# A change to a kernel

A Trainium2 kernel in raw Bass for eight cores. Each change is traced through the code before it is run; then its result is given, and at the end why.

## The inputs

From the reference program:

~~~python
D_MODEL = 2048
BATCH = 1
SEQ = 256
DEPTH = 1
GRID_W = 64
NA_HEADS = 16
NA_HEAD_DIM = 64
NA_WIDTH = NA_HEADS * NA_HEAD_DIM
NA_WIN_R = 8
NA_WIN_C = 16
GLA_HEADS = 4
GLA_DK = D_MODEL // (2 * GLA_HEADS)
GLA_DV = D_MODEL // GLA_HEADS
GLA_K = GLA_HEADS * GLA_DK
GLA_V = GLA_HEADS * GLA_DV
GLA_GATE_RANK = 16
GLA_TAU = 16.0
GLA_CHUNK = 64
PEER_HEADS = 8
PEER_NKEYS = 128
PEER_N = PEER_NKEYS * PEER_NKEYS
PEER_DKEY = 256
PEER_TOPK = 16
PEER_BLOCK = 128
PLE_DIM = 256
LN_EPS = 1e-5
DEEPNORM_ALPHA = (2.0 * DEPTH) ** 0.25
DEEPNORM_BETA = (8.0 * DEPTH) ** -0.25
IN_SPLITS = (NA_WIDTH, NA_WIDTH, NA_WIDTH, GLA_K, GLA_K, GLA_V, GLA_V, GLA_GATE_RANK, GLA_GATE_RANK, D_MODEL, D_MODEL)
IN_WIDTH = sum(IN_SPLITS)
IN_SPLIT_POINTS = tuple(int(c) for c in np.cumsum(IN_SPLITS)[:-1])
kernel_name = 'hybrid_natten_gla_peer_encoder'
_drawn_inputs = setup_inputs
def setup_inputs(seed: int = 0) -> dict:
    key = jax.random.key(seed)
    ks = jax.random.split(key, 25)
    def nrm(k, shape, scale):
        return jax.random.normal(k, shape, jnp.float32) * scale
    L, D = DEPTH, D_MODEL
    return {
        'x': nrm(ks[0], (BATCH, SEQ, D), 1.0),
        'p': nrm(ks[1], (L, BATCH, SEQ, PLE_DIM), 1.0),
        'ln_emb_g': 1.0 + nrm(ks[2], (D,), 0.02),
        'ln_emb_b': nrm(ks[3], (D,), 0.02),
        'w_in': nrm(ks[4], (L, D, IN_WIDTH), D ** -0.5),
        'b_in': nrm(ks[5], (L, IN_WIDTH), 0.01),
        'na_rpb': nrm(ks[6], (L, NA_HEADS, 2 * NA_WIN_R - 1, 2 * NA_WIN_C - 1), 0.1),
        'gla_gk_up_f': nrm(ks[7], (L, GLA_GATE_RANK, GLA_K), GLA_GATE_RANK ** -0.5),
        'gla_gk_bias_f': nrm(ks[8], (L, GLA_K), 0.01),
        'gla_gk_up_b': nrm(ks[9], (L, GLA_GATE_RANK, GLA_K), GLA_GATE_RANK ** -0.5),
        'gla_gk_bias_b': nrm(ks[10], (L, GLA_K), 0.01),
        'gla_norm_g': 1.0 + nrm(ks[11], (L, GLA_DV), 0.02),
        'w_proj_a': nrm(ks[12], (L, NA_WIDTH, D), NA_WIDTH ** -0.5),
        'w_proj_b': nrm(ks[13], (L, GLA_V, D), GLA_V ** -0.5),
        'w_out': nrm(ks[14], (L, D, D), DEEPNORM_BETA * D ** -0.5),
        'ln_a_g': 1.0 + nrm(ks[15], (L, D), 0.02),
        'ln_a_b': nrm(ks[16], (L, D), 0.02),
        'peer_wq': nrm(ks[17], (L, D, PEER_HEADS * PEER_DKEY), D ** -0.5),
        'peer_sub_keys': nrm(ks[18], (L, PEER_HEADS, 2, PEER_NKEYS, PEER_DKEY // 2), (PEER_DKEY // 2) ** -0.5),
        'peer_u': nrm(ks[19], (L, PEER_N, D), D ** -0.5),
        'peer_v': nrm(ks[20], (L, PEER_N, D), DEEPNORM_BETA),
        'w_ple': nrm(ks[21], (L, PLE_DIM, D), DEEPNORM_BETA * PLE_DIM ** -0.5),
        'w_ple_gate': nrm(ks[22], (L, D, D), D ** -0.5),
        'ln_b_g': 1.0 + nrm(ks[23], (L, D), 0.02),
        'ln_b_b': nrm(ks[24], (L, D), 0.02),
    }
def setup_inputs(seed=0):
    import zlib
    import numpy as np
    out = dict(_drawn_inputs(seed))
    spreads = {}
    factors = {'b_in': 2.969,
     'na_rpb': 2.956,
     'gla_gk_bias_f': 8.0,
     'gla_gk_bias_b': 8.0,
     'gla_norm_g': 3.68,
     'ln_b_g': 2.88,
     'ln_b_b': 2.837}
    for name, (base, spread) in spreads.items():
        noise = np.random.default_rng([zlib.crc32(name.encode()), seed]).standard_normal(out[name].shape)
        drawn = base * np.exp(spread * noise) if base else spread * noise
        out[name] = jnp.asarray(drawn.astype(out[name].dtype))
    for name, factor in factors.items():
        out[name] = (out[name] * factor).astype(out[name].dtype)
    return out
~~~

## The kernel

This version passes the check below. Parts that the changes do not touch are left out, as marked.

~~~python
from contextlib import ExitStack
import concourse.bass as bass
from concourse import mybir
CORES = 8
P = 128
D = 2048
T = 256
OWN = T // CORES
KC = D // P
FOLD = P // OWN
FW = D // FOLD
BLOCKS = T // P
NA_HEADS, NA_DIM, GRID_W, WIN_R, WIN_C = 16, 64, 64, 8, 16
NA_W = NA_HEADS * NA_DIM
GLA_HEADS, DK, DV, RANK, TAU = 4, 256, 512, 16, 16.0
GLA_K = GLA_HEADS * DK
KB = GLA_K // P
PEER_HEADS, NKEYS, TOPK = 8, 128, 16
HP = 2 * PEER_HEADS
SLOTS = PEER_HEADS * TOPK * OWN // P
PLE = 256
EPS = 1e-5
ALPHA = 2.0 ** 0.25
# ... lines 24 to 30 stand in the diff
C_GQ, C_GK = 3 * NA_W, 3 * NA_W + GLA_K
C_GV = C_GK + GLA_K
C_GG = C_GV + D
C_LR = C_GG + D
# ... lines 35 to 37 left out
TILE = D
# ... lines 39 to 42 left out
TILES_OF = {"gq": 8, "nq": 8, "gk": 8, "nk": 8, "nv": 8, "gg": KC, "ga": KC, "gb": KC, "gv": KC, "pa": NA_W // P,
# ... lines 44 to 47 left out
def _stream():
    lights = [(m, k) for m in SPREAD for k in range(TILES_OF[m])]
    heavies = [(m, k) for m in HEAVY for k in range(TILES_OF[m])]
    order, done, share = [], 0, 0
# ... lines 52 to 56 left out
    for at, tile in ((2, ("rank", 0)), (4, ("up", 0)), (8, ("up", 1))):
        order.insert(at, tile)
    return order
STREAM = _stream()
AT = {tile: n for n, tile in enumerate(STREAM)}
DONE = {m: AT[m, n - 1] + 1 for m, n in TILES_OF.items()}
GATHERS = len(STREAM)
ROWS_RING = 6
# ... lines 65 to 72 stand in the diff
         ["pq_t", "key_scores", "b_sum", "b_var"])
SHORT_AT = {name: n for n, name in enumerate(SHORT)}
FOLDED = ["a_g", "a_b", "b_g", "b_b", "norm", "gg", "ga", "gb", "gv", "q"]
K_IDENT = 0
K_GROUP = K_IDENT + P
K_SAME = K_GROUP + P
K_TOKEN = K_SAME + P
K_MASK = K_TOKEN + OWN
# ... lines 81 to 88 stand in the diff
V_NV = V_NK + KB
V_RANK = V_NV + KB
V_COLS = V_RANK + 1
class Line:
    def __init__(self, eng, sem, nop=False):
        self.eng, self.sem, self.n, self.nop = eng, sem, 0, nop
    def step(self, ins):
        self.n += 1
        ins.then_inc(self.sem, 1)
        self.eng.wait_ge(self.sem, self.n)
        if self.nop:
            self.eng.nop(nofuse=True)
def encoder_layer(nc, x_in, consts, vectors, folded, na_bias, w_in, w_rank, decay_up,
# ... lines 102 to 104 left out
    with ExitStack() as ctx:
        def sb(name, cols, dt=F32):
            return ctx.enter_context(nc.sbuf_tensor(name, [P, cols], dt))
        def sem(name):
            return ctx.enter_context(nc.semaphore(name))
        ring = sb("weight_ring", RING * TILE)
        const = sb("constants", K_COLS)
        vec = sb("vector_table", V_COLS)
        fold = sb("folded_tables", 3 * FW)
        xn = sb("x_normed", BLOCKS * D)
        h_t = sb("h_features", KC * T)
        logs = sb("decay_logs", 2 * BLOCKS * GLA_K)
        decay = sb("decays", 2 * KB * DECAY_W)
        k_t = sb("keys_by_feature", KB * T)
        bias = sb("na_bias_table", 4 * NEAR)
        gq = sb("gla_q", DK)
        nq = sb("na_q", 256)
        gq_t = sb("gla_q_t", DK)
        nq_t = sb("na_q_t", 256)
        att = sb("gla_att", BLOCKS * P)
        att_b = sb("gla_att_back", BLOCKS * P)
        rank_t = sb("rank_t", T)
        y_t = sb("na_out_t", KB * OWN)
        row_sums = sb("att_row_sums", P)
        group_sums = sb("att_group_sums", P)
        h_own = sb("h_own", FW)
# ... lines 131 to 162 left out
        na_s = logs[:, 2 * NA_W:2 * NA_W + 4 * NEAR]
        na_pt = logs[:, 3 * NA_W:3 * NA_W + 5 * P]
        key_t = xn[:, 0:HP * NKEYS]
        rows = xn[:, D:2 * D]
# ... lines 167 to 187 left out
        def bank(n, a=0, b=FW, p0=0, p1=P):
            return ps[p0:p1, n * FW + a:n * FW + b]
        ident = const[:, K_IDENT:K_IDENT + P]
# ... lines 191 to 194 left out
        iota_all = const[:, K_IOTA:K_IOTA + P]
        iota_tile = const[:, K_IOTA:K_IOTA + SLOTS]
        place = const[:, K_PLACE:K_PLACE + P]
        def mask(d):
# ... lines 199 to 207 stand in the diff
        def column(at):
            return vec[:, at:at + 1]
        def slot(pos, a=0, b=TILE, p0=0, p1=P):
            s = pos % RING * TILE
            return ring[p0:p1, s + a:s + b]
# ... lines 213 to 221 left out
        landed = [sem(f"tile_landed_{n}") for n in range(RING)]
        gathered = [sem(f"rows_gathered_{n}") for n in range(RING)]
        x_landed = [sem(f"x_landed_{n}") for n in range(2 * BLOCKS)]
        ident_landed, fold_landed, tables_landed, own_landed, keys_landed = (sem(n) for n in (
            "ident_landed", "folded_landed", "tables_landed", "own_landed", "keys_landed"))
        tile_used, hidden_done, rows_used = sem("tile_used"), sem("hidden_done"), sem("rows_used")
        consts_set = sem("consts_set")
        dve_line, act_line, top_line = sem("dve_line"), sem("act_line"), sem("top_line")
        emb_var, emb_std, emb_shift = sem("emb_var"), sem("emb_std"), sem("emb_shift")
        normed = [sem("normed_0"), sem("normed_1")]
# ... lines 232 to 237 stand in the diff
        heavy_act, heavy_dve = sem("all_tokens_taken_act"), sem("all_tokens_taken_dve")
        att_ready, sums_ready, shift_ready = sem("att_ready"), sem("row_sums_ready"), sem("att_shift_ready")
        gg_sig, a_sig, b_sig, rms_done = (sem(n) for n in ("gla_gate_sig", "sig_a_ready", "sig_b_ready", "rms_done"))
        na_max, na_exp, na_probs = sem("na_max"), sem("na_exp"), sem("na_probs")
        gains_done = sem("gains_done")
        merged, ln_square, h2_ready, out_ready = (sem(n) for n in (
            "merged", "ln_square", "h2_ready", "out_ready"))
        ple_sig, rest_ready, gates_shifted, gates_exp = (sem(n) for n in (
            "ple_sig", "residual2_ready", "gates_shifted", "gates_exp"))
        experts_ready, gelu_done, weights_ready = sem("experts_ready"), sem("gelu_done"), sem("expert_weights_ready")
        picks_coded, counted, held_ready, held_turned = (sem(n) for n in (
            "picks_coded", "experts_counted", "experts_held", "held_turned"))
        held_taken, picks_turned, picks_taken, ranked = (sem(n) for n in (
            "held_taken", "picks_turned", "picks_taken", "experts_ranked"))
        ranks_split, looked_up, lookup_taken, placed = (sem(n) for n in (
            "ranks_split", "ranks_looked_up", "lookup_taken", "picks_placed"))
        listed, once_ready, weights_placed, weights_moved = (sem(n) for n in (
            "experts_listed", "experts_once_ready", "weights_placed", "weights_moved"))
        out_stored = sem("out_stored")
        def short_bank(name):
            return 6 + SHORT_AT[name] % 2
        def wait_short(eng, name):
            eng.wait_ge(short_done, SHORT_AT[name] + 1)
        def wait_short_taken(eng, name):
            n = SHORT_AT[name]
            eng.wait_ge(short_taken[n % 2], n // 2 + 1)
# ... lines 264 to 267 left out
        def short_free(pe, name):
            n = SHORT_AT[name]
            emitted.append(name)
            assert len(emitted) == n + 1
            if n >= 2:
                pe.wait_ge(short_taken[n % 2], n // 2)
        block = ctx.enter_context(nc.Block())
        @block.sync
        def _(sp):
            def source(m, k):
                whole = {"pa": w_proj_a, "pb": w_proj_b, "wo": w_out, "wq": peer_wq, "pg": w_ple_gate, "ple": w_ple}
                if m in whole:
                    return slot(AT[m, k]), whole[m][k * P:(k + 1) * P, :]
# ... lines 281 to 288 stand in the diff
                for half in range(2):
                    a = tt * D + half * (D // 2)
                    sp.dma_start(xn[:, a:a + D // 2],
                                 x_in[2 * tt + half]).then_inc(x_landed[2 * tt + half], 16)
            for r in range(4):
                sp.dma_start(fold[32 * r:32 * r + FOLD, :], folded[r]).then_inc(fold_landed, 16)
            for pos, (m, k) in enumerate(STREAM):
                if (m, k) == ("up", 0):
                    sp.dma_start(const[:, K_SAME:K_COLS], consts[:, K_SAME:K_COLS]).then_inc(tables_landed, 16)
                if pos >= RING:
                    sp.wait_ge(tile_used, pos - RING + 1)
                dst, src = source(m, k)
                sp.dma_start(dst, src).then_inc(landed[pos % RING], 16)
# ... lines 302 to 304 left out
        @block.gpsimd
        def _(pool):
            pool.wait_ge(tile_used, AT["gk", 0])
            pool.dma_start(bias[:], na_bias).then_inc(own_landed, 16)
            pool.dma_start(p_own[:], p_t).then_inc(own_landed, 16)
            wait_short(pool, f"att_h{KC // 4 - 1}")
            pool.dma_start(key_t, keys).then_inc(keys_landed, 16)
            pool.wait_ge(experts_ready, 1)
            for n in range(2 * SLOTS):
                g = n % SLOTS
# ... lines 315 to 338 left out
        def _(pe):
            def mm(dst, lhs, rhs, start, stop):
                return pe.matmul(dst, lhs, rhs, start=start, stop=stop, skip_group_check=True)
# ... lines 342 to 344 left out
            def arrive(pos):
                pe.wait_ge(landed[pos % RING], 16 * (pos // RING + 1))
# ... lines 347 to 354 left out
            pe.wait_ge(feat_act, 4)
            pe.wait_ge(feat_dve, 4)
            pe.wait_ge(fold_landed, 16 * 4)
            pe.wait_ge(consts_set, 1)
# ... lines 359 to 366 stand in the diff
                    pe.wait_ge(rank_taken, 1)
                else:
# ... lines 369 to 378 stand in the diff
            def blocks_of(t):
                return lambda c: lambda k: t[:, k % 4 * P + k // 4 * OWN:k % 4 * P + (k // 4 + 1) * OWN]
            def light(m, k, lhs, table):
                pos, b = AT[m, k], LIGHT_BANK[m]
                wide = m not in ("gq", "nq")
                width = FW if wide else FW // 2
# ... lines 385 to 394 left out
                last = k == TILES_OF[m] - 1
                for j in range(per):
                    for c in range(FOLD):
                        a = j * (D // 2) + c * width
# ... lines 399 to 404 stand in the diff
                    n = list(HEAVY).index(m)
                    if n > 0:
                        pe.wait_ge(heavy_act, n)
                        pe.wait_ge(heavy_dve, n)
                    else:
                        pe.wait_ge(z_abs, 2)
                arrive(pos)
                for j in range(2):
                    kk, last = 2 * k + j, k == 7 and j == 1
# ... lines 414 to 429 stand in the diff
                short_free(pe, name)
# ... lines 431 to 448 stand in the diff
                    for kb in range(2):
                        for h in range(GLA_HEADS):
                            a = (d * KB + 2 * h + kb) * DECAY_W
                            ins = mm(bank(b, d * T, (d + 1) * T, OWN * h, OWN * (h + 1)), decay[:, a + T:a + T + OWN],
                                     decay[:, a:a + T], kb == 0, kb == 1)
                ins.then_inc(short_done, 1)
            def att_turned():
                wait_short_taken(pe, "att")
# ... lines 457 to 462 left out
                ins.then_inc(short_done, 1)
# ... lines 464 to 486 left out
            def short_table(job, name):
                short_free(pe, job)
                spread(bank(short_bank(job)), name).then_inc(short_done, 1)
            def na_scores(e):
# ... lines 491 to 493 left out
                wait_short_taken(pe, "nq_t")
# ... lines 495 to 501 left out
                ins.then_inc(short_done, 1)
            def na_turn(jb):
                name = f"na_p{jb}"
                pe.wait_ge(na_probs, 1)
                short_free(pe, name)
                n = short_bank(name)
# ... lines 508 to 518 stand in the diff
                wait_short_taken(pe, "na_p0")
                wait_short_taken(pe, "na_p1")
                pe.wait_ge(heavy_act, 3)
# ... lines 522 to 535 left out
                ins.then_inc(short_done, 1)
# ... lines 537 to 566 left out
            def look_up():
                pe.wait_ge(ranks_split, 1)
                pe.wait_ge(picks_taken, OWN // 4)
                for n in range(OWN // 4):
                    if n >= 3:
                        pe.wait_ge(lookup_taken, n - 2)
                    for t in range(4):
                        dst = bank(1 + n % 3, t * P, (t + 1) * P)
# ... lines 575 to 603 left out
            def key_scores():
# ... lines 605 to 613 left out
                ins.then_inc(short_done, 1)
            def gq_turned():
                wait_light_taken(pe, "gq")
                turn("gq_t", gq, 2)
            def nq_turned():
                wait_light_taken(pe, "nq")
# ... lines 620 to 622 left out
                turn("o_t", tmp, 4)
            def pq_turned():
                wait_light_taken(pe, "wq")
# ... lines 626 to 633 stand in the diff
            after[first].append(gla_att)
            after[first + 1].append(att_turned)
            after[first + 2].append(own_rows)
            after[first + 5].append(att_row_sums)
# ... lines 638 to 640 left out
            first = AT["nk", 7] + 3
# ... lines 642 to 644 left out
            first = AT["nv", 7] + 2
# ... lines 646 to 708 left out
        def _(act):
            line = Line(act, act_line)
            def taken(name, ins):
                ins.then_inc(short_taken[SHORT_AT[name] % 2], 1)
# ... lines 713 to 716 left out
            for tt in range(BLOCKS):
                act.wait_ge(emb_var, tt + 1)
                act.activation(ln_sd[:, 2 * tt:2 * tt + 1], ln_mv[:, 2 * tt + 1:2 * tt + 2], ACT.Sqrt,
                               bias=eps[:]).then_inc(emb_std, 1)
                if tt == 0:
                    act.wait_ge(emb_shift, 1)
                    act.activation(xn[:, 0:D], xn[:, 0:D], ACT.Identity, scale=ln_sd[:, 1:2],
                                   bias=ln_shift[:]).then_inc(normed[0], 1)
            act.wait_ge(ident_landed, 32)
            for g in range(4):
                act.wait_ge(turned, g + 1)
                for c in (4 * g, 4 * g + 1):
                    ins = act.activation(h_t[:, c * T:(c + 1) * T], bank(c // 2, c % 2 * T, (c % 2 + 1) * T), ACT.Identity,
# ... lines 730 to 737 stand in the diff
                act.activation(logs_abs[:, d * half:(d + 1) * half], ps[:, 0:half], ACT.Abs).then_inc(z_abs, 1)
            act.wait_ge(z_abs, 2)
            for d in range(2):
                v = logs_abs[:, d * half:(d + 1) * half]
                ins = act.activation(v, v, ACT.Exp, scale=-1.0)
            line.step(ins)
            for d in range(2):
                v = logs_abs[:, d * half:(d + 1) * half]
                act.activation(v, v, ACT.Ln, bias=1.0).then_inc(log_done, 1)
            def take_light(m, dst, func, scale=1.0, width=FW):
                act.wait_ge(tile_used, DONE[m])
# ... lines 749 to 764 stand in the diff
                    o = fb % 2 * T
                    ins = act.activation(dst[:, fb * step:fb * step + tokens], bank(fb // 2, o, o + tokens),
                                         ACT.Identity, bias=column(at + fb))
                ins.then_inc(heavy_act, 1)
            copy_short("nq_t", nq_t[:], 0, 256)
            take_light("gg", tmp[:], ACT.Sigmoid).then_inc(gg_sig, 1)
# ... lines 771 to 790 left out
            act.wait_ge(tile_used, DONE["nv"])
# ... lines 792 to 809 left out
            act.activation(gate[:], gate[:], ACT.Exp).then_inc(gates_exp, 1)
            for n in range(OWN // 4):
                act.wait_ge(picks_turned, n + 1)
                act.activation(row_t[:, n * FW:(n + 1) * FW], bank(1 + n % 3), ACT.Copy).then_inc(picks_taken, 1)
            act.wait_ge(held_turned, 1)
            act.activation(held_t, bank(0, P, 2 * P), ACT.Copy).then_inc(held_taken, 1)
# ... lines 816 to 822 left out
            act.activation(by_tile[:, 0:16], bank(0).rearrange("p (t g) -> p t g", g=SLOTS), ACT.Copy).then_inc(weights_ready, 1)
# ... lines 824 to 826 left out
        def _(dve):
            line = Line(dve, dve_line)
# ... lines 829 to 834 stand in the diff
                    if q % 2 == 0:
                        dve.wait_ge(x_landed[2 * tt + q // 2], 16)
# ... lines 837 to 842 left out
                if tt == 0:
                    dve.wait_ge(emb_var, 1)
                    dve.scalar_tensor_tensor(out=ln_shift[:], in0=ln_mv[:, 0:1], scalar=-1.0, in1=ln_sd[:, 1:2],
                                             op0=ALU.mult, op1=ALU.mult).then_inc(emb_shift, 1)
                else:
                    dve.wait_ge(emb_var, 2)
                    v = xn[:, tt * D:(tt + 1) * D]
                    dve.tensor_scalar(v, v, ln_mv[:, 2 * tt:2 * tt + 1], ln_sd[:, 2 * tt + 1:2 * tt + 2],
                                      ALU.subtract, ALU.mult).then_inc(normed[1], 1)
            dve.wait_ge(ident_landed, 32)
            for g in range(4):
# ... lines 854 to 857 left out
                ins.then_inc(feat_dve, 1)
            half = BLOCKS * GLA_K
            for d in range(2):
                dve.wait_ge(tile_used, AT["up", d] + 1)
                dve.tensor_scalar(logs[:, d * half:(d + 1) * half], ps[:, 0:half], 0.0, None, ALU.min).then_inc(z_min, 1)
            dve.wait_ge(z_min, 2)
            for d in range(2):
# ... lines 865 to 876 stand in the diff
                dve.wait_ge(tile_used, DONE[m])
                for fb in range(KB // 2, KB):
                    o = fb % 2 * T
# ... lines 880 to 899 left out
            taken("att", dve.tensor_copy(tmp[:], bank(short_bank("att"))))
# ... lines 901 to 912 left out
            taken("h_own", dve.tensor_copy(h_own[:], bank(short_bank("h_own"))))
            wait_short(dve, "row_sums")
            taken("row_sums", dve.tensor_copy(row_sums[:], bank(short_bank("row_sums"), 0, P)))
            wait_short_taken(dve, "row_sums")
            p = folded_table("gv")[0]
            g = slice(p, p + FOLD)
            dve.tensor_tensor(group_sums[g, :], row_sums[g, :], group[g, :], ALU.mult).then_inc(sums_ready, 1)
# ... lines 920 to 933 left out
            take_heavy("nk", V_NK, k_t, T, NEAR)
            dve.wait_ge(own_landed, 16 * 2)
            for e in range(2):
                name, s = f"na_s{e}", slice(2 * e * NEAR, 2 * (e + 1) * NEAR)
                wait_short(dve, name)
                taken(name, dve.tensor_tensor(na_s[:, s], bank(short_bank(name), 0, 2 * NEAR), bias[:, s], ALU.add))
            wait_short_taken(dve, "na_s0")
            wait_short_taken(dve, "na_s1")
            by_head = na_s.rearrange("p (g j) -> p g j", g=4)
            line.step(dve.tensor_reduce(small[:, 16:20], by_head, AX.X, ALU.max))
            dve.tensor_scalar(small[:, 8:12], small[:, 16:20], -1.0, None, ALU.mult).then_inc(na_max, 1)
            dve.wait_ge(na_exp, 1)
            line.step(dve.reciprocal(small[:, 20:24], small[:, 12:16]))
            dve.tensor_tensor(by_head, by_head, small[:, 20:24].unsqueeze(2).to_broadcast([P, 4, NEAR]),
                              ALU.mult).then_inc(na_probs, 1)
# ... lines 949 to 956 left out
            dve.wait_ge(tile_used, DONE["nv"])
            dve.tensor_copy(na_v[:, FW:NA_W + FAR_V], ps[:, FW:NA_W + FAR_V]).then_inc(heavy_dve, 1)
# ... lines 959 to 961 left out
            shift = vec[:, V_NV:V_NV + KB].rearrange("p (c b) -> p b c", b=2).unsqueeze(3).to_broadcast([P, 2, FOLD, OWN])
# ... lines 963 to 1024 left out
            for ab in range(2):
                r = ranks_f[:, ab * 2 * TOPK:(ab + 1) * 2 * TOPK].unsqueeze(2).to_broadcast([P, 2 * TOPK, TOPK])
                top.step(dve.tensor_tensor(matched, r, iota.unsqueeze(1).to_broadcast([P, 2 * TOPK, TOPK]), ALU.is_equal))
                for hh in range(2):
                    at = (2 * hh + ab) * TOPK
# ... lines 1030 to 1067 left out
            def take_ranks(n):
# ... lines 1069 to 1071 left out
                for t in range(4):
                    at = 4 * n + t
# ... lines 1074 to 1084 left out
            tiles = by_token(tile_of, 2 * SLOTS)
# ... lines 1086 to 1138 left out
            ins = dve.scalar_tensor_tensor(out=cur[:], in0=rest[:], scalar=1.0, in1=bank(LIGHT_BANK["y"]),
                                           op0=ALU.mult, op1=ALU.add, accum_out=small[:, 0:1])
            light_out("y", ins)
# ... lines 1142 to 1159 stand in the diff
    c[:, K_SAME:K_SAME + P] = p % OWN == q % OWN
    c[:, K_GROUP:K_GROUP + P] = p % 32 == q // OWN
    c[:, K_TOKEN:K_TOKEN + OWN] = p % OWN == np.arange(OWN)[None]
    c[:, K_IOTA:K_IOTA + P] = q
    k = np.arange(P)
# ... lines 1165 to 1199 stand in the diff
              "gg": b[C_GG:C_GG + D], "ga": b[C_GA:C_GA + D], "gb": b[C_GB:C_GB + D], "gv": b[C_GV:C_GV + D], "q": q}
    folded = np.zeros((4, FOLD, 3 * FW), b.dtype)
    for n, name in enumerate(FOLDED):
        folded[n % 4, :, n // 4 * FW:(n // 4 + 1) * FW] = tables[name].reshape(FOLD, FW)
    tiles = []
    for m, at in IN_COLS.items():
# ... lines 1206 to 1224 stand in the diff
    dr = kr[None] - qr[:, None] + WIN_R - 1
# ... lines 1226 to 1232 stand in the diff
    import numpy as np
    import concourse.bacc as bacc
    from concourse.bass_utils import run_bass_kernel_spmd
# ... lines 1236 to 1238 left out
    nc = bacc.Bacc("TRN2", target_bir_lowering=False, num_devices=CORES)
    args = {n: nc.dram_tensor(n, v.shape, mybir.dt.from_np(v.dtype), kind="ExternalInput").ap()
            for n, v in maps[0].items()}
# ... lines 1242 to 1246 stand in the diff
~~~

## The check

Each version is built for the chip and then run in the instruction-level simulator with its race detector on. The run must end, and the outputs must be finite and agree with the reference within bounds. A version can fail by a data race, a semaphore race, a deadlock, NaN or inf, wrong values, a read of memory that it has not written, or a refusal by the build. The simulator fills memory that was never written with NaN and refuses most reads of bytes that still belong to an earlier tile. The race detector takes semaphore waits and drains, with what follows from them, as order. Queue order serves between TensorE's matmuls and transposes, except in the row-tile case below; on another engine it does not order a compute instruction's write after an earlier compute instruction's read, whatever the distance. It also counts as data races, when nothing orders them, two engines on one PSUM bank and 32-partition quadrant, reads included; two matmuls from different row tiles of one tiling mode into one bank and quadrant; and two Pool instructions in which different Q7 cores both read or both write the same 16 partitions, the cores being counted from each operand's start partition. A wait on an engine's compute instruction covers its earlier compute instructions. Most reads of SBUF or PSUM bytes last written under another tensor's name are refused, padding included.

## Change 1, to the kernel above

~~~diff
--- before.py
+++ after.py
@@ -24,7 +24,8 @@
 LOWEST = -3.0e38
 MASKED = -1.0e30
 DECAY_W = T + OWN
-NEAR = T // GRID_W * (OWN + WIN_C // 2)
+NEAR_COLS = OWN + WIN_C // 2
+NEAR = T // GRID_W * NEAR_COLS
 FAR = NEAR - P
 FAR_V = NA_W // FOLD
 C_NQ, C_NK, C_NV = 0, NA_W, 2 * NA_W
@@ -65,8 +66,7 @@
 LIGHT = SPREAD + LATE + ("y",)
 LIGHT_AT = {m: n for n, m in enumerate(LIGHT)}
 LIGHT_BANK = {m: 4 + n % 2 for n, m in enumerate(LIGHT)}
-SHORT = ([f"decay{n}" for n in range(2 * KB)] +
-         ["gq_t", "nq_t", "att", "att_t", "h_own", "row_sums"] +
+SHORT = (["gq_t", "nq_t", "att", "att_t", "h_own", "row_sums"] +
          [f"att_h{n}" for n in range(KC // 4)] +
          ["norm", "na_s0", "na_s1", "na_p0", "na_p1", "o_t", "na_out", "na_out_t", "m_t", "a_sum", "a_var", "h2_t"] +
          [f"rows{n}" for n in range(FOLD)] +
@@ -81,8 +81,7 @@
 K_IOTA = K_MASK + 2 * BLOCKS * OWN
 K_PLACE = K_IOTA + P
 K_PART = K_PLACE + P
-K_SUMS = K_PART + 1
-K_COLS = K_SUMS + BLOCKS * 2 * DECAY_W
+K_COLS = K_PART + 1
 V_GAIN, V_SHIFT = 0, KC
 V_GK = 2 * KC
 V_NK = V_GK + KB
@@ -199,9 +198,10 @@
             a = K_MASK + d * BLOCKS * OWN
             m = const[:, a:a + BLOCKS * OWN].rearrange("p (j i) -> p j i", j=BLOCKS)
             return m.unsqueeze(2).to_broadcast([P, BLOCKS, GLA_HEADS, OWN])
-        def decay_sums(tb, d):
-            a = K_SUMS + (tb * 2 + d) * DECAY_W
-            return const[:, a:a + DECAY_W]
+        def decay_by_block(d):
+            return decay[:, d * KB * DECAY_W:(d + 1) * KB * DECAY_W].rearrange("p (f c) -> p f c", c=DECAY_W)
+        def scanned_by_block(d):
+            return logs[:, d * KB * T:(d + 1) * KB * T].rearrange("p (f t) -> p f t", t=T)
         def folded_table(name, a=0, b=FW):
             n = FOLDED.index(name)
             return 32 * (n % 4), n // 4 * FW + a, n // 4 * FW + b
@@ -232,6 +232,8 @@
         turned, feat_act, feat_dve = sem("x_turned"), sem("features_act"), sem("features_dve")
         rank_taken, z_min, z_abs = (sem(n) for n in ("rank_taken", "z_min", "z_abs"))
         log_done, logs_ready, decayed = sem("log_done"), sem("logs_ready"), sem("decayed")
+        logs_scanned, exponents_ready, decay_taken = sem("logs_scanned"), sem("exponents_ready"), sem("decay_taken")
+        same_run_set = sem("same_run_set")
         short_done = sem("short_done")
         short_taken = [sem("short_taken_6"), sem("short_taken_7")]
         light_taken = [sem("light_taken_4"), sem("light_taken_5")]
@@ -281,8 +283,8 @@
                 if m in IN_AT:
                     return slot(AT[m, k]), w_in[IN_AT[m] + k]
                 if m == "rank":
-                    return slot(AT[m, k], 0, KC * 64), w_rank
-                return slot(AT[m, k], 0, GLA_K, 32 * k, 32 * (k + 1)), decay_up[k]
+                    return slot(AT[m, k], 0, KC * 2 * RANK), w_rank
+                return slot(AT[m, k], 0, GLA_K, 32 * k, 32 * k + RANK + 1), decay_up[k]
             sp.dma_start(const[:, 0:K_SAME], consts[:, 0:K_SAME]).then_inc(ident_landed, 16)
             sp.dma_start(vec[:], vectors).then_inc(ident_landed, 16)
             for tt in range(BLOCKS):
@@ -359,8 +361,10 @@
             def low_rank():
                 arrive(AT["rank", 0])
                 for k in range(KC):
-                    ins = mm(bank(0, 0, T, 0, 64), slot(AT["rank", 0], k * 64, (k + 1) * 64), h_t[:, k * T:(k + 1) * T],
-                             k == 0, k == KC - 1)
+                    for d in range(2):
+                        a = (2 * k + d) * RANK
+                        ins = mm(bank(0, 0, T, 32 * d, 32 * d + RANK), slot(AT["rank", 0], a, a + RANK),
+                                 h_t[:, k * T:(k + 1) * T], k == 0, k == KC - 1)
                 ins.then_inc(tile_used, 1)
             def expand(d):
                 if d == 0:
@@ -369,10 +373,10 @@
                     pe.wait_ge(z_abs, 1)
                 arrive(AT["up", d])
                 r = slice(32 * d, 32 * d + RANK + 1)
-                for tb in range(BLOCKS):
-                    for n in range(2):
-                        ins = mm(bank(2 * tb + n), rank_t[r, tb * P:(tb + 1) * P],
-                                 slot(AT["up", d], n * FW, (n + 1) * FW, r.start, r.stop), True, True)
+                for fb in range(KB):
+                    o = fb % 2 * T
+                    ins = mm(bank(fb // 2, o, o + T), slot(AT["up", d], fb * P, (fb + 1) * P, r.start, r.stop), rank_t[r, :],
+                             True, True)
                 ins.then_inc(tile_used, 1)
             def own_columns(c):
                 return lambda k: h_t[:, k * T:k * T + OWN]
@@ -399,6 +403,10 @@
                         ins = mm(bank(b, 0, width, OWN * c, OWN * (c + 1)), lhs(c)(per * k + j), slot(pos, a, a + width),
                                  table is None and k == 0, last and j == per - 1)
                 ins.then_inc(tile_used, 1)
+            def by_row(kk):
+                return h_t[:, kk * T:(kk + 1) * T].rearrange("p (r c) -> p r c", c=GRID_W)
+            def by_near(t):
+                return t.rearrange("p (r c) -> p r c", c=NEAR_COLS)
             def heavy(m, k):
                 pos, tokens = AT[m, k], HEAVY[m]
                 if k == 0:
@@ -414,16 +422,19 @@
                     if m == "nv":
                         for n in range(2):
                             a = j * (D // 2) + n * FW
-                            mm(bank(n), h_t[:, kk * T:kk * T + P], slot(pos, a, a + FW), kk == 0, last)
+                            mm(bank(n), by_row(kk)[:, :, 0:OWN], slot(pos, a, a + FW), kk == 0, last)
                         for q in range(FOLD):
                             a = j * (D // 2) + q * FAR_V
-                            ins = mm(bank(2, 0, FAR_V, FAR * q, FAR * (q + 1)), h_t[:, kk * T + P:kk * T + NEAR],
+                            ins = mm(bank(2, 0, FAR_V, FAR * q, FAR * (q + 1)), by_row(kk)[:, :, OWN:NEAR_COLS],
                                      slot(pos, a, a + FAR_V), kk == 0, last)
                         continue
                     for fb in range(KB):
                         a, o = j * (D // 2) + fb * P, fb % 2 * T
-                        ins = mm(bank(fb // 2, o, o + tokens), slot(pos, a, a + P), h_t[:, kk * T:kk * T + tokens],
-                                 kk == 0 and fb % 2 == 0, last)
+                        if m == "nk":
+                            dst, src = by_near(bank(fb // 2, o, o + tokens)), by_row(kk)[:, :, 0:NEAR_COLS]
+                        else:
+                            dst, src = bank(fb // 2, o, o + tokens), h_t[:, kk * T:kk * T + tokens]
+                        ins = mm(dst, slot(pos, a, a + P), src, kk == 0 and fb % 2 == 0, last)
                 ins.then_inc(tile_used, 1)
             def turn(name, src, blocks, dst=None):
                 b = short_bank(name)
@@ -431,18 +442,9 @@
                 for n in range(blocks):
                     ins = pe.transpose(bank(b, n * P, (n + 1) * P), src[:, n * P:(n + 1) * P], ident)
                 ins.then_inc(short_done, 1)
-            def decay_exponents(n):
-                d, fb = n // KB, n % KB
-                name = f"decay{n}"
-                pe.wait_ge(logs_ready, 2)
-                pe.wait_ge(tables_landed, 16)
-                short_free(pe, name)
-                for tb in range(BLOCKS):
-                    a = (d * BLOCKS + tb) * GLA_K + fb * P
-                    ins = mm(bank(short_bank(name), 0, DECAY_W), logs[:, a:a + P], decay_sums(tb, d), tb == 0, tb == BLOCKS - 1)
-                ins.then_inc(short_done, 1)
             def gla_att():
                 pe.wait_ge(decayed, 1)
+                pe.wait_ge(tables_landed, 16)
                 b = short_bank("att")
                 short_free(pe, "att")
                 for d in range(2):
@@ -508,11 +510,12 @@
                 for g in range(4):
                     a = g * NEAR
                     if jb == 0:
-                        ins = pe.transpose(bank(n, g * P, (g + 1) * P), na_s[:, a:a + P], ident)
+                        ins = pe.transpose(bank(n, g * P, (g + 1) * P), by_near(na_s[:, a:a + NEAR])[:, :, 0:OWN], ident)
                         continue
                     for c in range(FOLD):
                         r = slice(OWN * c, OWN * (c + 1))
-                        ins = mm(bank(n, g * OWN, (g + 1) * OWN, r.start, r.stop), na_s[r, a + P:a + NEAR], ident[r, r],
+                        ins = mm(bank(n, g * OWN, (g + 1) * OWN, r.start, r.stop),
+                                 by_near(na_s[r, a:a + NEAR])[:, :, OWN:NEAR_COLS], ident[r, r],
                                  True, True)
                 ins.then_inc(short_done, 1)
             def na_values():
@@ -626,8 +629,6 @@
                 turn("pq_t", tmp, 4)
             after = {n: [] for n in range(len(STREAM))}
             first = AT["up", 1] + 6
-            for n in range(2 * KB):
-                after[first + n].append(lambda n=n: decay_exponents(n))
             after[first + 2 * KB].append(gq_turned)
             after[first + 2 * KB + 1].append(nq_turned)
             first = AT["gk", 7] + 8
@@ -730,8 +731,10 @@
                                          scale=column(V_GAIN + c), bias=column(V_SHIFT + c))
                 ins.then_inc(feat_act, 1)
             act.wait_ge(tile_used, AT["rank", 0] + 1)
-            act.activation(rank_t[0:64, :], bank(0, 0, T, 0, 64), ACT.Identity,
-                           bias=vec[0:64, V_RANK:V_RANK + 1]).then_inc(rank_taken, 1)
+            for d in range(2):
+                r = slice(32 * d, 32 * d + RANK)
+                ins = act.activation(rank_t[r, :], bank(0, 0, T, r.start, r.stop), ACT.Identity, bias=vec[r, V_RANK:V_RANK + 1])
+            ins.then_inc(rank_taken, 1)
             half = BLOCKS * GLA_K
             for d in range(2):
                 act.wait_ge(z_min, d + 1)
@@ -749,16 +752,21 @@
                 return act.activation(dst, bank(LIGHT_BANK[m], 0, width), func, scale=scale)
             def light_out(m, ins):
                 ins.then_inc(light_taken[LIGHT_AT[m] % 2], 1)
-            act.wait_ge(logs_ready, 2)
-            for n in range(2 * KB):
-                name = f"decay{n}"
-                wait_short(act, name)
-                taken(name, act.activation(decay[:, n * DECAY_W:(n + 1) * DECAY_W], bank(short_bank(name), 0, DECAY_W),
-                                           ACT.Exp, scale=1.0 / TAU))
-                if n == 2:
-                    light_out("gq", take_light("gq", gq[:], ACT.Copy, width=256))
-                if n == 10:
-                    light_out("nq", take_light("nq", nq[:], ACT.Copy, scale=NA_DIM ** -0.5, width=256))
+            light_out("gq", take_light("gq", gq[:], ACT.Copy, width=256))
+            from_own, to_end = (decay_by_block(d) for d in range(2))
+            sum_own, sum_end = (scanned_by_block(d) for d in range(2))
+            act.wait_ge(logs_scanned, 1)
+            act.activation(from_own[:, :, 0:OWN], sum_own[:, :, 0:OWN], ACT.Exp, scale=-1.0 / TAU)
+            act.activation(from_own[:, :, T:DECAY_W], sum_own[:, :, 0:OWN], ACT.Exp, scale=1.0 / TAU).then_inc(decay_taken, 1)
+            act.wait_ge(exponents_ready, 1)
+            act.activation(from_own[:, :, OWN:T], from_own[:, :, OWN:T], ACT.Exp, scale=1.0 / TAU).then_inc(decay_taken, 1)
+            act.wait_ge(logs_scanned, 2)
+            act.activation(to_end[:, :, OWN + 1:T], sum_end[:, :, OWN:T - 1], ACT.Exp, scale=1.0 / TAU).then_inc(decay_taken, 1)
+            act.wait_ge(exponents_ready, 2)
+            act.activation(to_end[:, :, T:DECAY_W], to_end[:, :, 0:OWN], ACT.Exp, scale=-1.0 / TAU).then_inc(decay_taken, 1)
+            act.wait_ge(decay_taken, 4)
+            act.activation(to_end[:, :, 0:OWN], to_end[:, :, 0:OWN], ACT.Exp, scale=1.0 / TAU).then_inc(decay_taken, 1)
+            light_out("nq", take_light("nq", nq[:], ACT.Copy, scale=NA_DIM ** -0.5, width=256))
             def take_heavy(m, at, dst, step, tokens):
                 act.wait_ge(tile_used, DONE[m])
                 for fb in range(KB // 2):
@@ -829,6 +837,11 @@
             def taken(name, ins):
                 ins.then_inc(short_taken[SHORT_AT[name] % 2], 1)
             dve.memset(ones[:], 1.0)
+            dve.memset(rank_t[:], 1.0)
+            runs = k_t[:].rearrange("p (f t) -> p f t", t=T)
+            line.step(dve.memset(k_t[:], 1.0))
+            dve.memset(runs[:, :, 0:1], 0.0)
+            dve.memset(runs[:, :, OWN:OWN + 1], 0.0).then_inc(same_run_set, 1)
             dve.memset(eps[:], EPS).then_inc(consts_set, 1)
             for tt in range(BLOCKS):
                 for q in range(4):
@@ -865,12 +878,27 @@
                 dve.wait_ge(log_done, d + 1)
                 v = logs[:, d * half:(d + 1) * half]
                 dve.tensor_tensor(v, v, logs_abs[:, d * half:(d + 1) * half], ALU.subtract).then_inc(logs_ready, 1)
+            dve.wait_ge(same_run_set, 1)
+            for d in range(2):
+                dve.wait_ge(logs_ready, d + 1)
+                v = logs[:, d * half:(d + 1) * half]
+                dve.tensor_tensor_scan(v, k_t[:], v, 0.0, ALU.mult, ALU.add).then_inc(logs_scanned, 1)
+            from_own, to_end = (decay_by_block(d) for d in range(2))
+            sum_own, sum_end = (scanned_by_block(d) for d in range(2))
+            dve.wait_ge(logs_scanned, 1)
+            dve.tensor_tensor(from_own[:, :, OWN:T], sum_own[:, :, T - 1:T].to_broadcast([P, KB, T - OWN]), sum_own[:, :, OWN:T],
+                              ALU.subtract).then_inc(exponents_ready, 1)
+            dve.wait_ge(logs_scanned, 2)
+            dve.tensor_scalar(to_end[:, :, 0:1], sum_end[:, :, OWN - 1:OWN], -1.0, None, ALU.mult)
+            dve.tensor_tensor(to_end[:, :, 1:OWN], sum_end[:, :, 0:OWN - 1], sum_end[:, :, OWN - 1:OWN].to_broadcast([P, KB, OWN - 1]),
+                              ALU.subtract).then_inc(exponents_ready, 1)
+            dve.memset(to_end[:, :, OWN:OWN + 1], 1.0)
             wait_short(dve, "gq_t")
             ins = dve.tensor_copy(gq_t[:], bank(short_bank("gq_t"), 0, 256))
             taken("gq_t", ins)
             wait_short_taken(dve, "gq_t")
-            wait_short_taken(dve, f"decay{2 * KB - 2}")
-            wait_short_taken(dve, f"decay{2 * KB - 1}")
+            dve.wait_ge(decay_taken, 5)
+            dve.wait_ge(tables_landed, 16)
             def light_out(m, ins):
                 ins.then_inc(light_taken[LIGHT_AT[m] % 2], 1)
             def take_heavy(m, at, dst, step, tokens):
@@ -1142,18 +1170,16 @@
             layer_norm("b", 2, 2, 3, tmp, out_ready)
 def _own_tokens(core):
     import numpy as np
-    own = np.arange(core * OWN, (core + 1) * OWN)
+    first = core * OWN
+    down = first % GRID_W >= GRID_W // 2
+    order = (first + OWN - 1 - np.arange(T) if down else first + np.arange(T)) % T
+    own, near = order[:OWN], order.reshape(T // GRID_W, GRID_W)[:, :NEAR_COLS].ravel()
     start = np.clip(own % GRID_W - WIN_C // 2, 0, GRID_W - WIN_C)
-    col = np.arange(T) % GRID_W
-    near = (col >= start.min()) & (col < start.min() + NEAR * GRID_W // T)
-    assert near[own].all() and start.max() + WIN_C <= start.min() + NEAR * GRID_W // T
-    far = ~near
-    near[own] = False
-    return own, np.concatenate([own, np.flatnonzero(near), np.flatnonzero(far)])
+    assert start.min() >= near.min() % GRID_W and start.max() + WIN_C - 1 <= near.max() % GRID_W
+    return own, order, near, down
 def _constants(core):
     import numpy as np
-    own, order = _own_tokens(core)
-    first, last = own[0], own[-1]
+    own, order, _, down = _own_tokens(core)
     c = np.zeros((P, K_COLS), np.float32)
     p, q = np.arange(P)[:, None], np.arange(P)[None]
     c[:, K_IDENT:K_IDENT + P] = p == q
@@ -1165,35 +1191,13 @@
     c[:, K_PLACE + 8 * (k % 16) + (k // 16 + k % 16 // 2) % 8] = k
     c[:, K_PART] = k
     seen = np.stack([order[:, None] <= own[None], order[:, None] > own[None]])
+    seen = seen[::-1] if down else seen
     c[:, K_MASK:K_MASK + 2 * BLOCKS * OWN] = (
         seen.reshape(2, BLOCKS, P, OWN).transpose(2, 0, 1, 3).reshape(P, -1))
-    t, j = order[:, None], order[None]
-    sums = np.zeros((2, T, DECAY_W), np.float32)
-    sums[0, :, :T] = ((j < t) & (t < first)).astype(np.float32) - ((first <= t) & (t <= j) & (j <= last))
-    sums[1, :, :T] = ((last < t) & (t < j)).astype(np.float32) - ((j <= t) & (t <= last) & (j >= first))
-    i = own[None]
-    sums[0, :, T:] = (first <= t) & (t <= i)
-    sums[1, :, T:] = (i <= t) & (t <= last)
-    c[:, K_SUMS:] = sums.reshape(2, BLOCKS, P, DECAY_W).transpose(2, 1, 0, 3).reshape(P, -1)
     return c
 def _shared(a):
     import numpy as np
     w, b = a["w_in"][0], a["b_in"][0]
-    w_rank = np.zeros((D, 64), w.dtype)
-    up = np.zeros((2, 32, GLA_K), w.dtype)
-    vectors = np.zeros((P, V_COLS), b.dtype)
-    for d, x in enumerate(("f", "b")):
-        at = C_LR + d * RANK
-        w_rank[:, 32 * d:32 * d + RANK] = w[:, at:at + RANK]
-        vectors[32 * d:32 * d + RANK, V_RANK] = b[at:at + RANK]
-        vectors[32 * d + RANK, V_RANK] = 1.0
-        up[d, :RANK] = a["gla_gk_up_" + x][0]
-        up[d, RANK] = a["gla_gk_bias_" + x][0]
-    vectors[:, V_GAIN:V_GAIN + KC] = a["ln_emb_g"].reshape(KC, P).T
-    vectors[:, V_SHIFT:V_SHIFT + KC] = a["ln_emb_b"].reshape(KC, P).T
-    vectors[:, V_GK:V_GK + KB] = b[C_GK:C_GK + GLA_K].reshape(KB, P).T
-    vectors[:, V_NK:V_NK + KB] = b[C_NK:C_NK + NA_W].reshape(KB, P).T
-    vectors[:, V_NV:V_NV + KB] = b[C_NV:C_NV + NA_W].reshape(KB, P).T
     q = np.concatenate([b[C_GQ:C_GQ + GLA_K].reshape(FOLD, -1), b[C_NQ:C_NQ + NA_W].reshape(FOLD, -1)], axis=1)
     tables = {"a_g": a["ln_a_g"], "a_b": a["ln_a_b"],
               "b_g": a["ln_b_g"], "b_b": a["ln_b_b"], "norm": np.tile(a["gla_norm_g"].reshape(-1), FOLD),
@@ -1206,19 +1210,17 @@
         rows = D // TILES_OF[m] // P
         cols = D // rows
         tiles.append(w[:, at:at + cols].reshape(TILES_OF[m], rows, P, cols).transpose(0, 2, 1, 3).reshape(-1, P, D))
-    return {"vectors": vectors, "folded": folded, "w_in": np.concatenate(tiles),
-            "w_rank": w_rank.reshape(KC, P, 64).transpose(1, 0, 2).reshape(P, KC * 64), "decay_up": up,
+    return {"folded": folded, "w_in": np.concatenate(tiles),
             "w_proj_a": a["w_proj_a"][0], "w_proj_b": a["w_proj_b"][0], "w_out": a["w_out"][0], "w_ple": a["w_ple"][0],
             "peer_wq": a["peer_wq"][0], "w_ple_gate": a["w_ple_gate"][0],
             "keys": a["peer_sub_keys"][0].reshape(HP, NKEYS, P).transpose(2, 0, 1).reshape(P, HP * NKEYS),
             "peer_u": a["peer_u"][0], "peer_v": a["peer_v"][0]}
 def _of_core(a, core):
     import numpy as np
-    own, order = _own_tokens(core)
+    own, order, near, down = _own_tokens(core)
     x = a["x"][0]
     n_rows = T // GRID_W
     assert n_rows <= WIN_R
-    near = order[:NEAR]
     qr, qc, kr, kc = own // GRID_W, own % GRID_W, near // GRID_W, near % GRID_W
     start = np.clip(qc - WIN_C // 2, 0, GRID_W - WIN_C)
     seen = (kc[None] >= start[:, None]) & (kc[None] < start[:, None] + WIN_C)
@@ -1226,7 +1228,24 @@
     dc = np.where(seen, kc[None] - qc[:, None] + WIN_C - 1, 0)
     table = np.where(seen[None], a["na_rpb"][0][:, dr, dc], np.float32(MASKED)).astype(x.dtype)
     table = table.reshape(FOLD, 2, 2, OWN, NEAR).transpose(0, 3, 2, 1, 4).reshape(P, 4 * NEAR)
-    return {"x_in": x[order].reshape(BLOCKS, P, 2, D // 2).transpose(0, 2, 1, 3).reshape(2 * BLOCKS, P, D // 2),
+    w, b = a["w_in"][0], a["b_in"][0]
+    w_rank = np.zeros((D, 2 * RANK), w.dtype)
+    up = np.zeros((2, RANK + 1, GLA_K), w.dtype)
+    vectors = np.zeros((P, V_COLS), b.dtype)
+    for d, name in enumerate(("b", "f") if down else ("f", "b")):
+        at = C_LR + (name == "b") * RANK
+        w_rank[:, RANK * d:RANK * (d + 1)] = w[:, at:at + RANK]
+        vectors[32 * d:32 * d + RANK, V_RANK] = b[at:at + RANK]
+        up[d, :RANK] = a["gla_gk_up_" + name][0]
+        up[d, RANK] = a["gla_gk_bias_" + name][0]
+    vectors[:, V_GAIN:V_GAIN + KC] = a["ln_emb_g"].reshape(KC, P).T
+    vectors[:, V_SHIFT:V_SHIFT + KC] = a["ln_emb_b"].reshape(KC, P).T
+    vectors[:, V_GK:V_GK + KB] = b[C_GK:C_GK + GLA_K].reshape(KB, P).T
+    vectors[:, V_NK:V_NK + KB] = b[C_NK:C_NK + NA_W].reshape(KB, P).T
+    vectors[:, V_NV:V_NV + KB] = b[C_NV:C_NV + NA_W].reshape(KB, P).T
+    return {"vectors": vectors, "decay_up": up,
+            "w_rank": w_rank.reshape(KC, P, 2 * RANK).transpose(1, 0, 2).reshape(P, KC * 2 * RANK),
+            "x_in": x[order].reshape(BLOCKS, P, 2, D // 2).transpose(0, 2, 1, 3).reshape(2 * BLOCKS, P, D // 2),
             "consts": _constants(core), "na_bias": table,
             "p_t": a["p"][0, 0][own].T.reshape(PLE // P, P, OWN).transpose(1, 0, 2).reshape(P, PLE // P * OWN)}
 def kernel(**inputs):
@@ -1242,5 +1261,7 @@
     out = nc.dram_tensor("out", (P, FW), mybir.dt.float32, kind="ExternalOutput").ap()
     encoder_layer(nc, out=out, **args)
     r = run_bass_kernel_spmd(nc, maps, core_ids=list(range(CORES)))
-    rows = [np.asarray(r.results[c]["out"]).reshape(FOLD, OWN, FW).transpose(1, 0, 2).reshape(OWN, D) for c in range(CORES)]
-    return np.concatenate(rows).reshape(1, T, D)
+    y = np.zeros((T, D), np.float32)
+    for c in range(CORES):
+        y[_own_tokens(c)[0]] = np.asarray(r.results[c]["out"]).reshape(FOLD, OWN, FW).transpose(1, 0, 2).reshape(OWN, D)
+    return y.reshape(1, T, D)
~~~

### Trace

1. The hunks in diff order.
   - `NEAR_COLS` = 40; NEAR stays 160, FAR 32.
   - `SHORT` loses 16 decay entries, so `gq_t` becomes entry 0.
   - `K_SUMS` is dropped from `const`.
   - New views `decay_by_block` and `scanned_by_block`.
   - New semaphores `logs_scanned`, `exponents_ready`, `decay_taken`, `same_run_set`.
   - The `rank`/`up` DMAs get narrower shapes.
   - `low_rank` runs two groups in bank 0; `expand` writes features by tokens in banks 0-3.
   - `heavy` and `na_turn` use strided views.
   - `decay_exponents` is removed; `gla_att` gains the `tables_landed` wait.
   - ACT writes `rank_t` in two pieces and forms the decays; DVE sets `rank_t` and `k_t`, scans `logs` and forms exponents.
   - The host changes token order, masks, gates and output placement.

2. Does interleaving in `low_rank` break a sum? For k=0, d=0 starts at partitions 0-15 and d=1 at 32-47; this repeats to k=15. The Trainium skill's PSUM page puts the zero region at bank times written quadrant. The d=1 start clears quadrant 1 only, and the d=0 sum survives. Both use all 128 rows, so no row tiles differ. The weight offset `(2*k+d)*RANK` ends at 512 = KC*32, which is what the DMA fills and what the host's reshape lays out.

3. Who writes row 16 of `rank_t`, the bias row? `dve.memset(rank_t[:], 1.0)` does, before the eps memset that signals `consts_set`. PE waits on that before `low_rank`, and ACT writes rows 0-15 and 32-47 only after PE's tile count. The second ACT write carries `rank_taken` and covers the first. PE reads rows 0-16 and 32-48; rows 16 and 48 hold 1.0, matching `up[d, RANK]`.

4. `expand(0)` has K=17 at partition 0, `expand(1)` at partition 32: different row tiles on the same banks. `pe.wait_ge(z_abs, 1)` separates them, and it follows the DVE read through `z_min`. Each output is 256 wide, fb=0 at bank 0 column 0, fb=3 at bank 1 column 256, fb=7 at bank 3 column 256. The start at the odd half clears bits, not data, and nothing accumulates afterwards. The ring DMA writes rows 32k to 32k+16, exactly those read. The 2048 columns land in `logs` as fb*256+t.

5. Scan mask: `line.step(dve.memset(k_t[:], 1.0))` completes before the zeros at columns 0 and 32 of each block; `same_run_set` covers both zero memsets. The state is mask*state+log, so it restarts at t=0 and t=32 of all 8 blocks. Scan 0 waits for `logs_ready` 1, scan 1 for 2. Could gk's copy into `k_t` overtake a scan read? ACT has waited `logs_scanned` 2 before `take_heavy`, and DVE has as well.

6. Forward algebra, d=0, S the running sum. Own key s: exp(-S[s]/16); query i: exp(S[i]/16); key s≥32: S[255]-S[s], the logs from s+1 to the end of the order. The order wraps and ends at first-1, so for a token before the block this is the removed table's sum from j+1 to first-1. At s=255 the exponent is 0. Wrong-side tokens get a finite value of at most 1 and are masked.

7. d=1. Column 32 is 1.0; column 33 takes exp(S[32]/16); column 255 takes S[254]. Own column 0 is -S[31], column s is S[s-1]-S[31]. The query is the exp of the negation, the sum from i to last. This matches the removed table: the key's own log is excluded for far keys and included for own keys.

8. Ordering in `decay`. ACT's increments: query part 1, from_own middle 2, to_end far 3, to_end query 4, own in place 5. The in-place exp over columns 0-31 would overwrite what exp number 4 reads; `act.wait_ge(decay_taken, 4)` closes that. The first from_own exp has no increment, but a later wait on ACT covers it. DVE's exponent writes are covered by `exponents_ready` 1 and 2. The column-32 memset comes after `exponents_ready` 2, yet ACT writes only 33 onward and 0-31, so no byte is shared. DVE precedes its remaining work with `decay_taken` 5. The line raising `decayed` is left out; `gla_att` waits on it.

9. Reuse of `logs` and `logs_abs`: the definition of `logs_abs` is left out. Even if it lay in `decay`, scan 0 is issued after both subtractions, and `logs_scanned` 1 covers them. Removed PE reads of `logs` are replaced by ACT reads, which DVE's `decay_taken` 5 wait covers before it writes `na_s`.

10. Among the removed waits: PE's `logs_ready` 2 and `tables_landed`. Bank 0's rewrite by gk still waits `z_abs` 2. Tables are waited on by PE in `gla_att` and DVE before its mask work. Shorts now start with `gq_t` in bank 6 and `nq_t` in bank 7, without a free wait. Those banks held the x transposes; `feat_act` 4 and `feat_dve` 4 were waited on before `low_rank`. `att` is entry 2 and waits `short_taken[0]` ≥ 1, raised by `gq_t`. Removing 16 leaves bank parity unchanged.

11. Deadlock? ACT now blocks on gq's tiles before the decays. PE's gk start needs only `z_abs` 2, already given. DVE's scans and exponents need nothing from ACT after `log_done`. PE's `gq_turned` needs gq taken, which is ACT's first item. The nq take waits for decays that depend only on finished scans. No cycle appears among the printed waits.

12. Neighbourhood views. `by_row(kk)[:, :, 0:40]` gives 4x40 = 160 columns into `by_near` of the bank; the odd half ends at 416 of 512. The values take columns 0-31 (128 rows) and 32-39 (32 rows); `na_turn` splits probabilities the same way, r-major on both sides. The bias uses `near` = the same 4x40. Each stationary view has one partition dim plus two free dims, totalling 128 or 32 columns, matching the output partitions. The far `na_turn` matmuls keep their row and column tiles in separate quadrants.

13. Host. Core 0: first=0, order 0..255, near columns 0-39, largest window end 23+15 = 38. Core 1: down, order 31+32=63 descending, near columns 63 to 24, smallest start 24; both asserts hold. Core 7 (first=224) is down: 255 descending to 0. Under reversal d=0 takes the "b" gates: positions after j up to i are tokens i..j-1, the removed backward sum, and `seen[::-1]` swaps the strict mask with it. `p_t`, `table` and the final `y[_own_tokens(c)[0]]` use the same reversed own order. The map merge is left out; the argument names are unchanged.

14. Operand rules: the scan's inputs both start at partition 0; ACT's pieces start at 0 and 32. Logs are non-positive, and the 32-token positive exponent is divided by 16, so overflow is not expected with these draws. Differences of running sums stay accurate at this length.

15. Weighed: no printed line yields a fault. The riskiest new access is the in-place exp of to_end columns 0-31, closed by `act.wait_ge(decay_taken, 4)`. Residual risk lies in left-out aliases and the builder's treatment of three-dimensional stationary views in `pe.transpose`, on which the Trainium skill does not say. The forecast is that the version passes.

Verdict before the run: it passes the check (chance of passing: 82 in 100).

### Result

The version was refused by the build.

~~~text
AssertionError: matmul: the stationary operand (lhsT) lowers to [[4096, 128], [64, 4], [1, 32]], which must be a [K, M] pattern with exactly one free dimension (got 3 dims including the partition dim); slice or rearrange lhsT so its free dims merge (the compiler back end: "RHS AP can only have one free dimension")
  line 340, in encoder_layer: @block.tensor
  line 692, in _: heavy(m, k)
  line 425, in heavy: mm(bank(n), by_row(kk)[:, :, 0:OWN], slot(pos, a, a + FW), kk == 0, last)
  line 343, in mm: return pe.matmul(dst, lhs, rhs, start=start, stop=stop, skip_group_check=True)
~~~

## Trying a fix

The message names the "nv" call `mm(bank(n), by_row(kk)[:, :, 0:OWN], ...)` in `heavy`. [4096, 128] is the partition dim of `h_t`; [64, 4] and [1, 32] are two free dims: four grid rows and their 32 columns. Those steps cannot merge, and a stationary operand may have one. The change set this off by keeping tokens in scan order. The same slip stands in the far "nv" call (4 by 8) and both branches of `na_turn`. A repair needs flat stationary operands in unchanged output rows. Near values split into one matmul per grid row, each filling 32 partitions. Eight-column pieces cannot start at quadrant bounds, so DVE packs far features into `far_t`. For `na_turn`, near-first ordering in `nk`'s output and the host's `near` makes the old flat slices right again; multi-dimensional operands remain on the moving side only.

~~~diff
--- before.py
+++ after.py
@@ -116,4 +116,5 @@
         decay = sb("decays", 2 * KB * DECAY_W)
         k_t = sb("keys_by_feature", KB * T)
+        far_t = sb("far_features", KC * FAR)
         bias = sb("na_bias_table", 4 * NEAR)
         gq = sb("gla_q", DK)
@@ -235,4 +236,5 @@
         logs_scanned, exponents_ready, decay_taken = sem("logs_scanned"), sem("exponents_ready"), sem("decay_taken")
         same_run_set = sem("same_run_set")
+        far_packed = sem("far_packed")
         short_done = sem("short_done")
         short_taken = [sem("short_taken_6"), sem("short_taken_7")]
@@ -406,10 +408,9 @@
             def by_row(kk):
                 return h_t[:, kk * T:(kk + 1) * T].rearrange("p (r c) -> p r c", c=GRID_W)
-            def by_near(t):
-                return t.rearrange("p (r c) -> p r c", c=NEAR_COLS)
             def heavy(m, k):
                 pos, tokens = AT[m, k], HEAVY[m]
                 if k == 0:
                     n = list(HEAVY).index(m)
+                    pe.wait_ge(far_packed, 1)
                     if n > 0:
                         pe.wait_ge(heavy_act, n)
@@ -423,8 +424,11 @@
                         for n in range(2):
                             a = j * (D // 2) + n * FW
-                            mm(bank(n), by_row(kk)[:, :, 0:OWN], slot(pos, a, a + FW), kk == 0, last)
+                            for r in range(T // GRID_W):
+                                o = kk * T + r * GRID_W
+                                mm(bank(n, 0, FW, OWN * r, OWN * (r + 1)), h_t[:, o:o + OWN], slot(pos, a, a + FW),
+                                   kk == 0, last)
                         for q in range(FOLD):
                             a = j * (D // 2) + q * FAR_V
-                            ins = mm(bank(2, 0, FAR_V, FAR * q, FAR * (q + 1)), by_row(kk)[:, :, OWN:NEAR_COLS],
+                            ins = mm(bank(2, 0, FAR_V, FAR * q, FAR * (q + 1)), far_t[:, kk * FAR:(kk + 1) * FAR],
                                      slot(pos, a, a + FAR_V), kk == 0, last)
                         continue
@@ -432,8 +436,11 @@
                         a, o = j * (D // 2) + fb * P, fb % 2 * T
                         if m == "nk":
-                            dst, src = by_near(bank(fb // 2, o, o + tokens)), by_row(kk)[:, :, 0:NEAR_COLS]
-                        else:
-                            dst, src = bank(fb // 2, o, o + tokens), h_t[:, kk * T:kk * T + tokens]
-                        ins = mm(dst, slot(pos, a, a + P), src, kk == 0 and fb % 2 == 0, last)
+                            dst = bank(fb // 2, o, o + P).rearrange("p (r c) -> p r c", c=OWN)
+                            mm(dst, slot(pos, a, a + P), by_row(kk)[:, :, 0:OWN], kk == 0 and fb % 2 == 0, last)
+                            dst = bank(fb // 2, o + P, o + NEAR).rearrange("p (r c) -> p r c", c=NEAR_COLS - OWN)
+                            ins = mm(dst, slot(pos, a, a + P), by_row(kk)[:, :, OWN:NEAR_COLS], False, last)
+                            continue
+                        ins = mm(bank(fb // 2, o, o + tokens), slot(pos, a, a + P), h_t[:, kk * T:kk * T + tokens],
+                                 kk == 0 and fb % 2 == 0, last)
                 ins.then_inc(tile_used, 1)
             def turn(name, src, blocks, dst=None):
@@ -511,10 +518,10 @@
                     a = g * NEAR
                     if jb == 0:
-                        ins = pe.transpose(bank(n, g * P, (g + 1) * P), by_near(na_s[:, a:a + NEAR])[:, :, 0:OWN], ident)
+                        ins = pe.transpose(bank(n, g * P, (g + 1) * P), na_s[:, a:a + P], ident)
                         continue
                     for c in range(FOLD):
                         r = slice(OWN * c, OWN * (c + 1))
                         ins = mm(bank(n, g * OWN, (g + 1) * OWN, r.start, r.stop),
-                                 by_near(na_s[r, a:a + NEAR])[:, :, OWN:NEAR_COLS], ident[r, r],
+                                 na_s[r, a + P:a + NEAR], ident[r, r],
                                  True, True)
                 ins.then_inc(short_done, 1)
@@ -870,4 +877,8 @@
                                             column(V_GAIN + c), column(V_SHIFT + c), ALU.mult, ALU.add)
                 ins.then_inc(feat_dve, 1)
+            dve.wait_ge(feat_act, 4)
+            dve.wait_ge(feat_dve, 4)
+            dve.tensor_copy(far_t[:].rearrange("p (a c) -> p a c", c=NEAR_COLS - OWN),
+                            h_t[:].rearrange("p (a c) -> p a c", c=GRID_W)[:, :, OWN:NEAR_COLS]).then_inc(far_packed, 1)
             half = BLOCKS * GLA_K
             for d in range(2):
@@ -1174,5 +1185,6 @@
     down = first % GRID_W >= GRID_W // 2
     order = (first + OWN - 1 - np.arange(T) if down else first + np.arange(T)) % T
-    own, near = order[:OWN], order.reshape(T // GRID_W, GRID_W)[:, :NEAR_COLS].ravel()
+    own, grid = order[:OWN], order.reshape(T // GRID_W, GRID_W)
+    near = np.concatenate([grid[:, :OWN].ravel(), grid[:, OWN:NEAR_COLS].ravel()])
     start = np.clip(own % GRID_W - WIN_C // 2, 0, GRID_W - WIN_C)
     assert start.min() >= near.min() % GRID_W and start.max() + WIN_C - 1 <= near.max() % GRID_W
~~~

Every printed stationary operand now has one free dim, and keys, values, probabilities and bias share the near-first order. `far_t` takes 512 columns, fewer than the 1152 that dropping `K_SUMS` freed. The far `nk` matmul has no start, so its columns are first written over bits cleared by the even block's start. `far_packed` orders the copy before PE. What remains is a second fault in the scan or decay code, hidden until now by the build error. Chance of passing: 77 in 100.

The patched version passed the check.

The run confirms that the patched version builds and passes; it was not run on a chip. The patch cures the fault. `nk` keeps its strided views as moving operands. The patch gives up the single 128-column `nv` matmul per bank for four of 32 columns, splits each `nk` matmul in two and spends 512 columns on `far_t`. `gk` and `nk` also wait for `far_packed`, though `nv` alone reads `far_t`. The `na_turn` hunks were not tested alone.

## Why change 1 failed

The rule that decides the case is the build's: a stationary operand is a [K, M] pattern with one free dimension. Free dims such as these merge only where the outer step equals the inner count times the inner step, and a grid row of 64 is wider than the columns kept of it. Before the change the host's token order put the near tokens first, so the contiguous slice `h_t[:, kk * T:kk * T + P]` held the tokens that the matmul needed.

On a chip. The build refuses this version, so no program exists and nothing reaches a chip.

The trace in hindsight. Step 12 went wrong. It counted "one partition dim plus two free dims, totalling 128 or 32 columns" and took a matching column total as enough. Whether two free dims are legal for a stationary operand was assumed; step 15 then left it as a residual risk and still forecast a pass. The step had found the exact form that the build rejects. The changed pattern was new to this kernel, whose earlier printed stationary operands have a single free dim each, so it needed a rule, not a count.

Step 15's statement that no printed line yields a fault was false: the first `nv` matmul in `heavy` is one. Of the stationary views the step named only those in `pe.transpose` as a risk, while the `nv` matmuls carry the same kind of view, and it was one of them that the build refused. The patched version passed with the scan, the decays and the gates as the change wrote them.

To carry over. When a change replaces a contiguous stationary operand of a matmul by a rearranged slice, write out its steps and counts and check that the free dims merge into one; a matching total of columns does not show it.
